# Front phase opening: block-0 RMS statistics, warm-up activations and the spread of inverse roots through split matmuls

A Trainium2 kernel in raw Bass, reviewed for correctness before it was run.

## The reference

~~~python
import math
import jax, jax.numpy as jnp
from jax import lax
import numpy as np
D_MODEL = 1024
BATCH = 1
SEQ = 2048
DEPTH = 2
GRID_W = 64
CTX_LEN = 256
N_MIXERS = 2
N_A = (DEPTH + 1) // 2
N_B = DEPTH // 2
N_HEADS = 8
NOPE_DIM = 128
ROPE_DIM = 64
V_DIM = 128
Q_LORA = 384
KV_LORA = 256
ATTN_W = N_HEADS * V_DIM
MLA_IN = Q_LORA + KV_LORA + ROPE_DIM + ATTN_W
ROPE_BASE = 10000.0
Q_BLOCK = 128
CONV_W = D_MODEL
CONV_K = 31
CONV_PAD = CONV_K // 2
EPS = 1e-6
kernel_name = "hybrid_mla_conformer_prefix_dit"
def rms_norm(x, g):
    xf = x.astype(jnp.float32)
    y = xf * lax.rsqrt(jnp.mean(xf * xf, axis=-1, keepdims=True) + EPS)
    return (y * g.astype(jnp.float32)).astype(x.dtype)
def layer_norm(x, g, b):
    xf = x.astype(jnp.float32)
    mu = jnp.mean(xf, axis=-1, keepdims=True)
    var = jnp.mean(jnp.square(xf - mu), axis=-1, keepdims=True)
    y = (xf - mu) * lax.rsqrt(var + EPS)
    return (y * g.astype(jnp.float32) + b.astype(jnp.float32)).astype(x.dtype)
def axial_rope_tables(n_tokens, dtype):
    rows_n = n_tokens // GRID_W
    rows = jnp.repeat(jnp.arange(rows_n, dtype=jnp.float32), GRID_W)
    cols = jnp.tile(jnp.arange(GRID_W, dtype=jnp.float32), rows_n)
    half = ROPE_DIM // 2
    freqs = 1.0 / (ROPE_BASE ** (jnp.arange(0, half, 2, dtype=jnp.float32) / half))
    ang_r = rows[:, None] * freqs[None, :]
    ang_c = cols[:, None] * freqs[None, :]
    return tuple(t.astype(dtype) for t in (jnp.cos(ang_r), jnp.sin(ang_r), jnp.cos(ang_c), jnp.sin(ang_c)))
def _rotate(x, cos, sin):
    x1, x2 = jnp.split(x, 2, axis=-1)
    return jnp.concatenate([x1 * cos - x2 * sin, x1 * sin + x2 * cos], axis=-1)
def rope_2d(x, tables):
    cr, sr, cc, sc = tables
    xr, xc = jnp.split(x, 2, axis=-1)
    return jnp.concatenate([_rotate(xr, cr, sr), _rotate(xc, cc, sc)], axis=-1)
def mla_qkv(h, w_in, g_q, w_uq, g_kv, w_ukv, tables):
    b, l, _ = h.shape
    u = h @ w_in
    cq, ckv, kr, gate = jnp.split(u, [Q_LORA, Q_LORA + KV_LORA, Q_LORA + KV_LORA + ROPE_DIM], axis=-1)
    q = (rms_norm(cq, g_q) @ w_uq).reshape(b, l, N_HEADS, NOPE_DIM + ROPE_DIM).transpose(0, 2, 1, 3)
    kv = (rms_norm(ckv, g_kv) @ w_ukv).reshape(b, l, N_HEADS, NOPE_DIM + V_DIM).transpose(0, 2, 1, 3)
    k_nope, v = jnp.split(kv, [NOPE_DIM], axis=-1)
    q_nope, q_rope = jnp.split(q, [NOPE_DIM], axis=-1)
    if tables is not None:
        q_rope = rope_2d(q_rope, tables)
        kr = rope_2d(kr, tables)
    k_rope = jnp.broadcast_to(kr[:, None], (b, N_HEADS, l, ROPE_DIM))
    q = jnp.concatenate([q_nope, q_rope], axis=-1)
    k = jnp.concatenate([k_nope, k_rope], axis=-1)
    return q, k, v, gate
def block_attention(q, k, v):
    b, h, lq, dq = q.shape
    dv = v.shape[-1]
    nb = lq // Q_BLOCK
    scale = 1.0 / math.sqrt(dq)
    qb = q.reshape(b, h, nb, Q_BLOCK, dq).transpose(2, 0, 1, 3, 4)
    def one_block(qi):
        s = jnp.einsum('bhqd,bhkd->bhqk', qi, k).astype(jnp.float32) * scale
        p = jax.nn.softmax(s, axis=-1).astype(v.dtype)
        return jnp.einsum('bhqk,bhkd->bhqd', p, v)
    o = lax.map(one_block, qb)
    return o.transpose(1, 0, 3, 2, 4).reshape(b, lq, h * dv)
def conformer_conv_branch(h, w_in, w_dw, b_dw, g_ln, b_ln, w_o):
    a, bgl, g = jnp.split(h @ w_in, 3, axis=-1)
    u = a * jax.nn.sigmoid(bgl)
    u = lax.conv_general_dilated(u, w_dw, window_strides=(1,), padding=[(CONV_PAD, CONV_PAD)],
                                 dimension_numbers=('NWC', 'WIO', 'NWC'),
                                 feature_group_count=CONV_W) + b_dw
    u = jax.nn.silu(layer_norm(u, g_ln, b_ln)) * jax.nn.silu(g)
    return u @ w_o
def setup_inputs(seed: int = 0) -> dict:
    key = jax.random.key(seed)
    ks = iter(jax.random.split(key, 32))
    f32 = jnp.float32
    def nrm(shape, scale):
        return jax.random.normal(next(ks), shape, f32) * scale
    d = D_MODEL
    return {
        "x": nrm((BATCH, SEQ, d), 1.0),
        "c": nrm((BATCH, d), 1.0),
        "ctx": nrm((BATCH, CTX_LEN, d), 1.0),
        "c_ctx": nrm((d,), 1.0),
        "w_mod": nrm((DEPTH, d, 3 * d), 0.3 * d ** -0.5),
        "b_mod": nrm((DEPTH, 3 * d), 0.01),
        "g_pre": 1.0 + nrm((DEPTH, d), 0.02),
        "g_post": 1.0 + nrm((DEPTH, d), 0.02),
        "mla_w_in": nrm((N_A, d, MLA_IN), d ** -0.5),
        "mla_g_q": 1.0 + nrm((N_A, Q_LORA), 0.02),
        "mla_w_uq": nrm((N_A, Q_LORA, N_HEADS * (NOPE_DIM + ROPE_DIM)), Q_LORA ** -0.5),
        "mla_g_kv": 1.0 + nrm((N_A, KV_LORA), 0.02),
        "mla_w_ukv": nrm((N_A, KV_LORA, N_HEADS * (NOPE_DIM + V_DIM)), KV_LORA ** -0.5),
        "mla_w_o": nrm((N_A, ATTN_W, d), ATTN_W ** -0.5),
        "cv_w_in": nrm((N_B, d, 3 * CONV_W), d ** -0.5),
        "cv_w_dw": nrm((N_B, CONV_K, 1, CONV_W), CONV_K ** -0.5),
        "cv_b_dw": nrm((N_B, CONV_W), 0.01),
        "cv_g_ln": 1.0 + nrm((N_B, CONV_W), 0.02),
        "cv_b_ln": nrm((N_B, CONV_W), 0.01),
        "cv_w_o": nrm((N_B, CONV_W, d), CONV_W ** -0.5),
    }
def reference(x, c, ctx, c_ctx, w_mod, b_mod, g_pre, g_post,
              mla_w_in, mla_g_q, mla_w_uq, mla_g_kv, mla_w_ukv, mla_w_o,
              cv_w_in, cv_w_dw, cv_b_dw, cv_g_ln, cv_b_ln, cv_w_o):
    b, s, d = x.shape
    tables = axial_rope_tables(s, x.dtype)
    sc = jax.nn.silu(c)
    sc_ctx = jax.nn.silu(c_ctx)
    for i in range(DEPTH):
        last = i == DEPTH - 1
        j = i // N_MIXERS
        shift_x, scale_x, gate_x = jnp.split((sc @ w_mod[i] + b_mod[i])[:, None, :], 3, axis=-1)
        shift_c, scale_c, gate_c = jnp.split(sc_ctx @ w_mod[i] + b_mod[i], 3, axis=-1)
        hx = rms_norm(x, g_pre[i]) * (1.0 + scale_x) + shift_x
        hc = rms_norm(ctx, g_pre[i]) * (1.0 + scale_c) + shift_c
        if i % N_MIXERS == 0:
            qx, kx, vx, gx = mla_qkv(hx, mla_w_in[j], mla_g_q[j], mla_w_uq[j], mla_g_kv[j], mla_w_ukv[j], tables)
            qc, kc, vc, gc = mla_qkv(hc, mla_w_in[j], mla_g_q[j], mla_w_uq[j], mla_g_kv[j], mla_w_ukv[j], None)
            ox = block_attention(qx, jnp.concatenate([kx, kc], axis=2), jnp.concatenate([vx, vc], axis=2))
            yx = (ox * jax.nn.silu(gx)) @ mla_w_o[j]
            if not last:
                oc = block_attention(qc, kc, vc)
                yc = (oc * jax.nn.silu(gc)) @ mla_w_o[j]
        else:
            yx = conformer_conv_branch(hx, cv_w_in[j], cv_w_dw[j], cv_b_dw[j], cv_g_ln[j], cv_b_ln[j], cv_w_o[j])
            if not last:
                yc = conformer_conv_branch(hc, cv_w_in[j], cv_w_dw[j], cv_b_dw[j], cv_g_ln[j], cv_b_ln[j], cv_w_o[j])
        x = x + gate_x * rms_norm(yx, g_post[i])
        if not last:
            ctx = ctx + gate_c * rms_norm(yc, g_post[i])
    return x
_drawn_inputs = setup_inputs
def setup_inputs(seed=0):
    import zlib
    import numpy as np
    out = dict(_drawn_inputs(seed))
    spreads = {}
    factors = {'ctx': 5.01,
     'c_ctx': 3.106,
     'b_mod': 3.262,
     'g_pre': 8.0,
     'g_post': 8.0,
     'mla_g_q': 8.0,
     'mla_g_kv': 8.0,
     'cv_b_dw': 46.778,
     'cv_g_ln': 35.909,
     'cv_b_ln': 64.0}
    for name, (base, spread) in spreads.items():
        noise = np.random.default_rng([zlib.crc32(name.encode()), seed]).standard_normal(out[name].shape)
        drawn = base * np.exp(spread * noise) if base else spread * noise
        out[name] = __import__('jax').numpy.asarray(drawn.astype(out[name].dtype))
    for name, factor in factors.items():
        out[name] = (out[name] * factor).astype(out[name].dtype)
    return out
~~~

## The kernel before

This version passed the check below.

Parts that the change does not touch are left out, as marked.

~~~python
import itertools
from contextlib import ExitStack
import numpy as np
import concourse.bass as bass
from concourse import mybir
F32 = mybir.dt.float32
F32R = mybir.dt.float32r
ALU = mybir.AluOpType
ACT = mybir.ActivationFunctionType
AXX = mybir.AxisListType.X
P = 128
D = 1024
KD = D // P
SEQ, CTX = 2048, 256
TOK = SEQ + CTX
BLK = 512
NBLK = SEQ // BLK
HEADS, NOPE, ROPE, VDIM = 8, 128, 64, 128
QL, KVL = 384, 256
KQ, KKV = QL // P, KVL // P
CONV_K, PAD = 31, 15
PHASES = 8
CCH = P // PHASES
NCOL = SEQ // PHASES
OFFS = 5
EPS = 1e-6
GRID_W = 64
SCALE = (NOPE + ROPE) ** -0.5
NKT = TOK // P
NCHUNK = 5
MOD_TILES = 2 * 3 * KD
MOD_FIRST = 2 * KD
MOD_LATER = MOD_TILES - MOD_FIRST
def chunk(c):
    return slice(c * BLK, min((c + 1) * BLK, TOK))
class Chain:
    def __init__(self, eng, sem, base=0):
        self.eng, self.sem, self.base, self.n = eng, sem, base, 0
    def __call__(self, ins):
        self.n += 1
        ins.then_inc(self.sem, 1)
        self.eng.wait_ge(self.sem, self.base + self.n)
class Net:
    def __init__(self, nc, stack):
        self.nc, self.stack = nc, stack
    def sem(self, name):
        return self.nc.alloc_semaphore(name=name)
    def sems(self, name, n):
        return [self.sem(f"{name}{i}") for i in range(n)]
CW_HOME = 194560
HOMES = (0, 1, 3, 2)
FIRST_WEIGHTS, FIRST_LOWS, FIRST_HIGHS = 209152, (73728, 145408), (167936, 49152)
FIRST_BLOCKS, SPLIT_BLOCKS = (1, 3, 0, 2), (3, 0, 2, 1)
FIRST_DONE = (KD - 1, 3)
FIRST_HOME = 110592
TAPPED = (0, 2, 4)
LOAD_AT = ((0, 8), (2, 8), (4, 9))
TURN_AT = ((2, 8, 9), (4, 9, 10), (6, 7, 9))
SUM_AT = ((3, 1), (5, 1), (7, 0))
TAP_RUNS = (((0, 10), (2, 6)), ((2, 11), (4, 7)), ((4, 11), (6, 5)))
STEP_LIST = [(g, s) for g in range(KD) for s in range({6: 10, 7: 8}.get(g, 12))]
# ... lines 62 to 65 left out
TAP_STEPS = [x for run in TAP_RUNS for x in spread(*run)]
FIRST_BYTES = 16 * TOK + 40 * BLK
def placed(nc, name, shape, dtype, at):
    with ExitStack() as st:
        if at:
            st.enter_context(nc.sbuf_tensor("to_" + name, [P, at // 4], F32))
        return st.enter_context(nc.sbuf_tensor(name, shape, dtype))
def load_first(nc, net, sp, pieces):
    for x in pieces:
        if x < 2 * NCHUNK:
            dst, src, sem = ((net.kr_raw, net.kr, net.s_krin), (net.k_raw, net.kn[0], net.s_k1))[x // NCHUNK]
            sp.dma_start(dst[:, chunk(x % NCHUNK)], src[:, chunk(x % NCHUNK)]).then_inc(sem, 16)
        elif x == 2 * NCHUNK:
            sp.dma_start(net.qst[:, 0], net.qn[0, :, 0:BLK]).then_inc(net.s_q[0], 16)
# ... lines 80 to 94 left out
def first_low(nc, net, dve, step):
    if step == 0:
        dve.wait_ge(net.s_krhi, 1)
        nc.vector.tensor_tensor(net.krlo[:], net.kr_raw[:], net.krhi[:].bitcast(F32), ALU.subtract).then_inc(net.s_kr, 1)
    if step == 1:
        for c in range(NCHUNK):
            dve.wait_ge(net.s_khi, c + 1)
            nc.vector.tensor_tensor(net.klo[:, chunk(c)], net.k_raw[:, chunk(c)], net.khi[:, chunk(c)].bitcast(F32),
                                    ALU.subtract).then_inc(net.s_klo, 1)
    if step == 2:
        dve.wait_ge(net.s_qhi, 2)
        nc.vector.tensor_tensor(net.qlo[:, 0], net.qst[:, 0], net.qhi[:, 0].bitcast(F32), ALU.subtract)
        nc.vector.tensor_tensor(net.qr_hl[ROPE:P, 0], net.qrst[ROPE:P, 0], net.qr_hl[ROPE:P, 0].bitcast(F32),
                                ALU.subtract).then_inc(net.s_qlo, 1)
def load_heads(nc, net, sp, p):
    sp.dma_start(net.o_raw[:, p % 2], net.og[:, :, p * NCOL:(p + 1) * NCOL].rearrange("k p n -> p k n")
# ... lines 111 to 114 left out
def heads_low(nc, net, dve, p):
    dve.wait_ge(net.s_ohi, p + 1)
    nc.vector.tensor_tensor(net.o_lo[:, p % 2], net.o_raw[:, p % 2], net.o_hi[:, p % 2].bitcast(F32),
                            ALU.subtract).then_inc(net.s_olo, 1)
def w_o0_high(nc, net, act, k):
    act.wait_ge(net.s_w0[k], 16)
    nc.scalar.activation(net.w0hi[:, k], net.w0raw[:, k], ACT.Copy).then_inc(net.s_w0hi, 1)
def w_o0_low(nc, net, dve, k):
    dve.wait_ge(net.s_w0hi, k + 1)
    nc.vector.tensor_tensor(net.w0lo[:, k], net.w0raw[:, k], net.w0hi[:, k].bitcast(F32),
                            ALU.subtract).then_inc(net.s_w0lo, 1)
def first_tile(halves, k):
    return halves[k // (KD // 2)][:, k % (KD // 2)]
def first_step(nc, net, out, side, k):
    c = slice(k * P, (k + 1) * P)
    return split3(nc, out, net.first_whi[:, side, c], net.first_wlo[:, side, c], first_tile(net.first_hi, k),
                  first_tile(net.first_lo, k), k == 0, k == KD - 1)
def root_mean(nc, net, out, sums, n):
    return nc.scalar.activation(out, sums, ACT.Sqrt, scale=1.0 / n, bias=net.eps[:])
def split3(nc, out, whi, wlo, xhi, xlo, first, last):
# ... lines 135 to 142 left out
RAWS, GATES, QS, KEYS, VALS = (tuple(f"{n}{i}" for i in range(k)) for n, k in (("R", 6), ("G", 8), ("U", 6), ("K", 2), ("V", 2)))
CHUNKS = RAWS + GATES + QS + KEYS + VALS
FIRST = ("R3", "R4", "R0", "R1", "R2", "R5", "G0", "G1")
SLICES = tuple(f"S{k}" for k in range(KD))
ORDERS = [SLICES + tuple("G2 G3 G4 G5 K0 K1 V0 V1 U0 G6 U1 U2 U3 U4 G7 U5".split())]
ORDERS += [tuple("R3 R4 R5 R0 R1 R2 G0 G1 K0 G2 K1 G3 V0 G4 V1 U0 G5 U1 U2 U3 U4 G6 U5 G7".split())] * (NBLK - 2)
ORDERS += [tuple("R3 R4 R5 R0 R1 R2 G0 C3 C4 C5 G1 G2 G3 K0 K1 V0 V1 U0 U1 G4 U2 U3 G5 U4 U5 G6 G7".split())]
OPENING = {"rope_in": "S6", "cols": SLICES[1:] + ("G2",), "rows": SLICES[3:7], "x_root": "G3", "x_store": "G4", "x_spread": "G5",
           "scaled": ("K1", "V0", "V1", "G6", "U2", "U3", "U4", "G7"), "kv_sum": "G2", "kv_root": "G3", "kv_split": "G4",
           "q_sum": "G3", "q_root": "G4", "q_split": "K0", "k_rope": "G3"}
MIDDLE = {"rope_in": "R3", "cols": ("R3", "R4", "R5", "R0", "R1", "R2", "G0", "G1"), "rows": ("R3", "R4", "R5", "R0"),
          "x_root": "R1", "x_store": "R2", "x_spread": "G0", "scaled": ("G1", "K0", "G2", "K1", "G3", "V0", "G4", "V1"),
          "kv_sum": "R1", "kv_root": "R2", "kv_split": "G0", "q_sum": "G1", "q_root": "K0", "q_split": "G2", "k_rope": "G0"}
CLOSING = {**MIDDLE, "cols": (), "rows": (), "x_root": "", "x_store": "", "x_spread": "", "scaled": ("R3", "R4", "R5", "R0"),
           "q_sum": "C3", "q_root": "C4", "q_split": "C5"}
STEPS = [OPENING] + [MIDDLE] * (NBLK - 2) + [CLOSING]
CTX_COLS_AT, CTX_ROWS_AT = ("U3", "U4", "G6", "G7"), ("U1", "U2")
FIRST_LOADS = {"U0": (0, 1), "U1": (2, 3), "G4": (4, 5, 6), "U2": (7, 8), "U3": (9, 10, 11, 12)}
FIRST_AT = ("G5", "U5", "G6")
SHUFFLE = [(i + ROPE // 4) % (ROPE // 2) for i in range(ROPE // 2)]
def front(nc, net):
    R = BLK // P
    MR = 7
    hid = [(net.x, b * BLK, R, 0) for b in range(NBLK)] + [(net.ctx, 0, CTX // P, 1)]
    cols = [(net.x_cols, b * BLK, BLK) for b in range(NBLK)] + [(net.ctx_cols, 0, CTX)]
    LAST = NBLK - 1
    seq = [(t, n) for t in range(NBLK) for n in ORDERS[t]]
    NG = len(seq)
# ... lines 171 to 194 left out
    NOB, NROPES = sum(in_ob), sum(by_dve)
# ... lines 196 to 199 left out
    with nc.cleanup_on_exit(), ExitStack() as st:
        sb = lambda n, s, d=F32: st.enter_context(nc.sbuf_tensor("fr_" + n, s, d))
# ... lines 202 to 212 left out
        wmod2 = sb("w_mod", [P, 2, D])
        hhi, hlo = (h0hi, h1hi), (h0lo, h1lo)
        raw = lat[:, 0:6 * BLK].rearrange("p (m n) -> p m n", m=6)
        xn = lat[:, 6 * BLK:11 * BLK].rearrange("p (m n) -> p m n", m=5)
        ssum = lat[:, 11 * BLK:12 * BLK]
        sum_hi, sum_lo, ones_r = (sb(n, [P, w], F32R) for n, w in (("sum_hi", BLK), ("sum_lo", BLK), ("ones_r", P)))
        wmod1 = lat.rearrange("p (r n) -> p r n", r=MR)
        rawc = sb("rawc", [P, 3, CTX])
        xhi, xlo = sb("xhi", [P, 5, BLK], F32R), sb("xlo", [P, 5, BLK], F32R)
        cond = [wmod2[:, 1], placed(nc, "fr_cond", [P, D], F32, 0)]
        chi, clo = sb("chi", [P, KKV, CTX], F32R), sb("clo", [P, KKV, CTX], F32R)
        cs = sb("cs", [P, 2, BLK])
        t2 = sb("t2", [P, BLK])
        rob = sb("rob", [P, 2, BLK])
        c_row = sb("c_row", [1, D])
        squared = [ob[:, 0:2], ob[:, 2:4], rs[:], rob[:]]
        msum = sb("msum", [P, MOD_FIRST, 2])
        sx, rx = sb("sx", [P, R]), sb("rx", [P, R])
        gq, gkv = sb("gq", [P, KQ]), sb("gkv", [P, KKV])
        wst2 = sb("w2", [P, D])
        ps = net.ps
        SUM = ps[:, 4:6]
        spread_roots = ps[:, 2]
        s_xc = net.sems("fr_x_cols_in", KD)
        s_mw, s_w = net.sems("fr_mod_in", MOD_FIRST), net.sems("fr_w_in", 3)
        s_st, s_rst = net.s_st, net.sems("fr_rstored", 2)
        s_c, s_again = net.sems("fr_c_in", 2), net.sems("fr_mod_again", 2)
        (s_small, s_gains, s_csilu, s_mdot, s_mod, s_amul, s_add, s_whi, s_wlo, s_ss, s_rt, s_rx, s_slice, s_h,
         s_hhi, s_hlo, s_out, s_eva, s_evd, s_sq, s_ssum, s_sum, s_root, s_rinv, s_xn, s_xhi, s_xlo, s_cs, s_rob,
         s_rope, s_kr, s_krot, s_const, s_xr, s_rxst, s_rxin, s_xsq, s_xadd, s_xroot, s_xinv) = (net.sem("fr_" + n) for n in (
             "small", "gains", "csilu", "mod_dot", "mod", "amul", "add", "whi", "wlo", "ss", "rt", "rx", "slice",
             "h", "hhi", "hlo", "out", "eva", "evd", "sq", "ssum", "sum", "root", "rinv", "xn", "xhi", "xlo", "cs_in",
             "rob", "rope", "kr_stored", "kr_read", "const", "x_rows_in", "x_roots_stored", "x_roots_in",
             "x_squared", "x_added", "x_root", "x_inverse"))
        mod, amul, cc = net.mod, net.amul, net.cc
        block = st.enter_context(nc.Block())
        SMALL = 4 * 16
# ... lines 250 to 269 left out
        def _(sp):
            def load_x(b, k):
                src, n, w = cols[b]
                if b:
                    sp.wait_ge(s_h, (b - 1) * KD + k + 1)
                sp.dma_start(xc[:, k, 0:w], src[k, :, n:n + w]).then_inc(s_xc[k], 16)
            def load_rows(b, r):
                src, n, tiles, _ = hid[b]
# ... lines 278 to 287 left out
            def load_roots(b):
                w = width(b)
                sp.wait_ge(s_rxst, 16 * b)
                sp.wait_ge(s_h, b * KD)
                sp.dma_start(rsx[:, 0:w], net.x_roots[b:b + 1, 0:w].to_broadcast([P, w])).then_inc(s_rxin, 16)
            def load_w(g):
                name = seq[g][1]
# ... lines 295 to 303 left out
            for r in range(KD // 2):
                sp.dma_start(xc[:, 2 * r:2 * r + 2], net.x_first[:, 2 * r:2 * r + 2]).then_inc(s_xc[r], 16)
            for k in range(3):
                load_mod(k)
# ... lines 308 to 336 left out
            for g, (t, name) in enumerate(seq):
# ... lines 338 to 342 left out
                if g == 3:
                    load_rows(1, 0)
                    sp.dma_start(cond[1][:], net.c_rows[1:2, :].to_broadcast([P, D])).then_inc(s_c[1], 16)
                    for dst, src in ((net.gpost, net.g_post), (net.phase, net.phase_in), (gq, net.g_q), (gkv, net.g_kv)):
                        sp.dma_start(dst[:], src).then_inc(s_gains, 16)
# ... lines 348 to 380 left out
                if t == LAST and name == "U0":
                    stored = ob_of[out_at(t, "K1")]
                    for k in range(4):
                        sp.wait_ge(s_st[k], 16 * len(range(k, stored, 4)))
                    for u in (5 * (t - 1), 5 * t):
                        sp.wait_ge(s_rst[u % 2], 16 * (u // 2 + 1))
                    sp.wait_ge(s_kr, 16)
                if t == LAST and name in FIRST_LOADS:
                    load_first(nc, net, sp, FIRST_LOADS[name])
            stores(NG - 1)
            net.front_stores = [16 * len(range(k, NOB, 4)) for k in range(4)]
            for k in range(2):
                sp.wait_ge(s_rst[k], 16 * len(range(k, NROPES + NBLK, 2)))
            sp.wait_ge(s_kr, 16)
        @block.tensor
        def _(pe):
            def block_sum():
                pe.wait_ge(s_c[0], 16)
                for half in range(2):
                    mm = nc.tensor.matmul(ps[:, half], net.ones[0:1, :], c_row[:, half * BLK:(half + 1) * BLK], start=True,
                                          stop=True)
                mm.then_inc(s_xroot, 1)
                pe.wait_ge(s_xadd, 3)
                for j in range(R):
                    nc.tensor.matmul(ps[:, R + j, 0:1], squared[0][:, 0, j * P:(j + 1) * P], net.ones[:, 0:1], start=True,
                                     stop=False)
                pe.wait_ge(s_xadd, 4)
                for j in range(R):
                    mm = nc.tensor.matmul(ps[:, R + j, 0:1], t2[:, j * P:(j + 1) * P], net.ones[:, 0:1], start=False, stop=True)
                mm.then_inc(s_xroot, 1)
                pe.wait_ge(s_xinv, 2)
                nc.tensor.matmul(spread_roots, net.ones[:], t2[:], start=True, stop=True).then_inc(s_xroot, 1)
            def first_slice(k, ws):
                w = lambda side, o: side[:, ws, o * P:(o + 1) * P]
                outputs = range(len(FIRST))
                pe.wait_ge(s_whi, k + 1)
                pe.wait_ge(s_hhi, k + 1)
                if k == 0:
                    pe.wait_ge(s_csilu, 1)
                for o in outputs:
                    if k == 0 and o == 2:
                        pe.wait_ge(s_xinv, 3)
                    nc.tensor.matmul(ps[:, o], w(whi, o), h0hi[:, k], start=k == 0, stop=False)
                pe.wait_ge(s_wlo, k + 1)
                if k < KD - 1:
                    for o in outputs:
                        nc.tensor.matmul(ps[:, o], w(wlo, o), h0hi[:, k], start=False, stop=False)
                    pe.wait_ge(s_hlo, k + 1)
                    for o in outputs:
                        mm = nc.tensor.matmul(ps[:, o], w(whi, o), h0lo[:, k], start=False, stop=False)
                    mm.then_inc(s_slice, 1)
                    return
                pe.wait_ge(s_hlo, k + 1)
                for o in outputs:
                    nc.tensor.matmul(ps[:, o], w(wlo, o), h0hi[:, k], start=False, stop=False)
                    nc.tensor.matmul(ps[:, o], w(whi, o), h0lo[:, k], start=False, stop=True).then_inc(s_out, 1)
            def column_sum(t, which):
                n = norm_of(t, which)
                w = parts(which)[2]
                pe.wait_ge(s_ssum, n + 1)
# ... lines 441 to 444 left out
                if which == "c":
                    nc.tensor.matmul(SUM[:, n % 2, 0:w], net.ones[:], ssum[:, 0:w], start=True, stop=True).then_inc(s_sum, 1)
                    return
                nc.tensor.matmul(SUM[:, n % 2, 0:w], ones_r[:], sum_hi[:, 0:w], start=True, stop=False)
                nc.tensor.matmul(SUM[:, n % 2, 0:w], ones_r[:], sum_lo[:, 0:w], start=False, stop=True).then_inc(s_sum, 1)
            pe.wait_ge(s_const, 3)
            block_sum()
            for g, (t, name) in enumerate(seq):
# ... lines 453 to 459 left out
                for o, (kind, i, e, w, ctx) in enumerate(outs[g], first_out[g]):
# ... lines 461 to 481 left out
                    else:
                        kc, x0 = (KKV, KV0) if kind == "key" else (KQ, 0)
                        for k in range(kc):
                            c = slice((e * kc + k) * P, (e * kc + k + 1) * P)
                            a, b = (chi[:, k], clo[:, k]) if ctx else (xhi[:, x0 + k], xlo[:, x0 + k])
                            mm = split3(nc, out, whi[:, ws, c], wlo[:, ws, c], a, b, k == 0, k == kc - 1)
                    mm.then_inc(s_out, 1)
                if name == STEPS[t]["kv_sum"]:
                    column_sum(t, "kv")
# ... lines 491 to 495 left out
        def _(act):
            def block_squares(r):
                act.wait_ge(s_xc[r], 16)
                nc.scalar.activation(squared[r], xc[:, 2 * r:2 * r + 2], ACT.Square).then_inc(s_xsq, 1)
            def squares(b, r):
                i = R * (b - 1) + r
                act.wait_ge(s_xr, 16 * (i + 1))
                nc.scalar.activation(xr[:], xr[:], ACT.Square, accum_out=sx[:, r:r + 1]).then_inc(s_ss, 1)
            def root_x(b):
                tiles = hid[b][2]
                act.wait_ge(s_ss, R * (b - 1) + tiles)
                if b > 1:
                    act.wait_ge(s_rxst, 16 * (b - 1))
                root_mean(nc, net, rx[:, 0:tiles], sx[:, 0:tiles], D).then_inc(s_rt, 1)
            def w_high(g):
                n = width_of(seq[g][1])
# ... lines 512 to 526 left out
            def square(t, which):
# ... lines 528 to 532 left out
                else:
# ... lines 534 to 536 left out
                    src = raw[:, x0:x0 + kc]
                nc.scalar.activation(xn[:, x0:x0 + kc, 0:w], src, ACT.Square).then_inc(s_sq, 1)
            def root(t, which):
                n, (_, kc, w) = norm_of(t, which), parts(which)
                act.wait_ge(s_sum, n + 1)
                if n >= 2:
                    act.wait_ge(s_xn, done_parts(t, which) - (2 if which == "q" else 3))
                root_mean(nc, net, rs[:, n % 2, 0:w], SUM[:, n % 2, 0:w], kc * P).then_inc(s_root, 1)
            def latent_high(t, which):
                x0, kc, w = parts(which)
                d = done_parts(t, which)
                if t and which != "c":
                    act.wait_ge(s_out, first_out[start_of[t]])
                for k in range(kc):
                    act.wait_ge(s_xn, d + k + 1)
                    dst = chi[:, k] if which == "c" else xhi[:, x0 + k]
                    nc.scalar.activation(dst, xn[:, x0 + k, 0:w], ACT.Copy).then_inc(s_xhi, 1)
            act.dma_start(c_row[:], net.c_rows[0:1, :]).then_inc(s_c[0], 16)
            for dst, src in ((cc, net.c_cols), (net.bm, net.b_mod), (net.gpre, net.g_pre), (net.ident, net.ident_in)):
                act.dma_start(dst[:], src).then_inc(s_small, 16)
            act.wait_ge(s_xroot, 1)
            nc.scalar.activation(cond[0], ps[:, 0:2].rearrange("p a n -> p (a n)"), ACT.Silu).then_inc(s_csilu, 1)
            for r in range(KD // 2):
                block_squares(r)
            act.wait_ge(s_small, SMALL)
            nc.scalar.activation(cc[:], cc[:], ACT.Silu).then_inc(s_csilu, 1)
            act.wait_ge(s_const, 2)
            nc.scalar.activation(sx[:, 0:1], net.eps[:], ACT.Sqrt).then_inc(s_const, 1)
            act.wait_ge(s_const, 4)
            act.wait_ge(s_xroot, 2)
            root_mean(nc, net, sx[:], ps[:, R:2 * R, 0], D).then_inc(s_xroot, 1)
            w_high(0)
            hidden_high(0, 0)
            nc.scalar.activation(rsx[:], spread_roots, ACT.Copy).then_inc(s_xinv, 1)
            w_high(1)
            for g, (t, name) in enumerate(seq):
                at = STEPS[t]
                if g + 2 < NG:
                    w_high(g + 2)
                if g < KD - 1:
                    hidden_high(0, g + 1)
                if name in at["rows"]:
                    squares(t + 1, at["rows"].index(name))
                if name == at["x_root"]:
                    root_x(t + 1)
                if t == LAST - 1:
                    if name in CTX_ROWS_AT:
                        squares(t + 2, CTX_ROWS_AT.index(name))
                    if name == "U4":
                        root_x(t + 2)
# ... lines 587 to 626 left out
                            act.wait_ge(s_st[b % 4], 16 * (b // 4))
                        dst, func = ob[:, b % 4, 0:w], ACT.Silu if kind == "G" else ACT.Copy
                    nc.scalar.activation(dst, ps[:, o if o < KD else o % 4, 0:w], func).then_inc(s_eva, 1)
                    if t == 0 and (kind, i) == ("R", 4):
                        square(t, "kv")
                    if t == 0 and (kind, i) == ("R", 2):
                        square(t, "q")
                if t == 0 and name == "G4":
                    act.wait_ge(s_c[1], 16)
                    nc.scalar.activation(cond[1][:], cond[1][:], ACT.Silu).then_inc(s_csilu, 1)
        @block.vector
        def _(dve):
            def inverse(b):
                tiles = hid[b][2]
                dve.wait_ge(s_rt, b)
                nc.vector.reciprocal(rx[:, 0:tiles], rx[:, 0:tiles]).then_inc(s_rx, 1)
            def block_statistics():
                add = lambda out, x, y: nc.vector.tensor_tensor(out, x, y, ALU.add).then_inc(s_xadd, 1)
                total = squared[0]
                for r in (1, 2):
                    dve.wait_ge(s_xsq, r + 1)
                    if r == 2:
                        dve.wait_ge(s_xadd, 1)
                    add(total, total, squared[r])
                dve.wait_ge(s_xadd, 2)
                add(total[:, 0], total[:, 0], total[:, 1])
                dve.wait_ge(s_xsq, KD // 2)
                add(t2[:], squared[3][:, 0], squared[3][:, 1])
            def block_inverse():
                dve.wait_ge(s_xroot, 3)
                nc.vector.reciprocal(rx[:], sx[:]).then_inc(s_xinv, 1)
                dve.wait_ge(s_xinv, 1)
                nc.vector.tensor_tensor(t2.rearrange("p (j n) -> p j n", j=R), net.ident[:].unsqueeze(1).to_broadcast([P, R, P]),
                                        rx[:].unsqueeze(2).to_broadcast([P, R, P]), ALU.mult).then_inc(s_xinv, 1)
            def scaled(b, k):
                s, n, w = hid[b][3], b * KD + k, width(b)
                if b == 0:
                    dve.wait_ge(s_xc[k // 2], 16)
                else:
                    dve.wait_ge(s_xc[k], 16 * (b + (k < KD // 2)))
                if k == 0 and b:
                    dve.wait_ge(s_rxin, 16 * b)
                    if s:
                        dve.wait_ge(s_amul, KD + 1)
                if b == 0:
                    dve.wait_ge(s_amul, k + 1)
                if n == 0:
                    dve.wait_ge(s_xroot, 4)
                if n == 1:
                    dve.wait_ge(s_xinv, 3)
                if n >= 2:
                    dve.wait_ge(s_hlo, n - 1)
                nc.vector.scalar_tensor_tensor(out=tmp[:, n % 2, 0:w], in0=xc[:, k, 0:w], scalar=amul[:, 0, k, s:s + 1],
                                               in1=rsx[:, 0:w] if n else spread_roots, op0=ALU.mult, op1=ALU.mult).then_inc(s_h, 1)
            def hidden_low(b, k):
                s, n, w = hid[b][3], b * KD + k, width(b)
                dve.wait_ge(s_hhi, n + 1)
                nc.vector.scalar_tensor_tensor(out=hlo[b % 2][:, k, 0:w], in0=tmp[:, n % 2, 0:w], scalar=mod[:, k, s:s + 1],
                                               in1=hhi[b % 2][:, k, 0:w].bitcast(F32), op0=ALU.add,
                                               op1=ALU.subtract).then_inc(s_hlo, 1)
            def w_low(g):
                n = width_of(seq[g][1])
                dve.wait_ge(s_whi, g + 1)
                nc.vector.tensor_tensor(wlo[:, g % 3, 0:n], w_slot(g)[:, 0:n], whi[:, g % 3, 0:n].bitcast(F32),
                                        ALU.subtract).then_inc(s_wlo, 1)
            def square_sum(t, which):
                n, (x0, kc, w) = norm_of(t, which), parts(which)
                dve.wait_ge(s_sq, n + 1)
# ... lines 695 to 697 left out
                if which == "c":
                    add.then_inc(s_ssum, 1)
                    return
                add.then_inc(s_add, 1)
                before = 2 * n + sum(norm_of(u, "q") < n for u in range(NBLK))
                dve.wait_ge(s_add, before + 1)
                if kc == 3:
                    nc.vector.tensor_tensor(ssum[:, 0:w], ssum[:, 0:w], xn[:, x0 + 2, 0:w], ALU.add).then_inc(s_add, 1)
                    dve.wait_ge(s_add, before + 2)
                nc.vector.tensor_copy(sum_hi[:, 0:w], ssum[:, 0:w]).then_inc(s_add, 1)
                dve.wait_ge(s_add, before + kc)
                nc.vector.tensor_tensor(sum_lo[:, 0:w], ssum[:, 0:w], sum_hi[:, 0:w].bitcast(F32), ALU.subtract
# ... lines 710 to 722 left out
            def latent_low(t, which):
                x0, kc, w = parts(which)
                d = done_parts(t, which)
                for k in range(kc):
                    dve.wait_ge(s_xhi, d + k + 1)
                    hi, lo = (chi[:, k], clo[:, k]) if which == "c" else (xhi[:, x0 + k], xlo[:, x0 + k])
                    nc.vector.tensor_tensor(lo, xn[:, x0 + k, 0:w], hi.bitcast(F32), ALU.subtract).then_inc(s_xlo, 1)
            def rotate(u, src, read):
                if u >= 2:
                    dve.wait_ge(s_rst[u % 2], 16 * (u // 2))
                if u:
                    dve.wait_ge(s_rope, u)
                nc.vector.stream_shuffle(t2[:], src, SHUFFLE).then_inc(s_rob, 1)
                nc.vector.tensor_tensor(rob[:, u % 2], src, cs[:, 0], ALU.mult).then_inc(read, 1)
                dve.wait_ge(s_rob, 2 * u + 1)
                nc.vector.tensor_tensor(t2[:], t2[:], cs[:, 1], ALU.mult).then_inc(s_rob, 1)
                dve.wait_ge(s_rob, 2 * u + 2)
                nc.vector.tensor_tensor(rob[:, u % 2], rob[:, u % 2], t2[:], ALU.add).then_inc(s_rope, 1)
            def dot(i, s, w):
                nc.vector.scalar_tensor_tensor(out=w, in0=w, scalar=1.0, in1=cond[s][:, 0:D], op0=ALU.mult, op1=ALU.mult,
                                               accum_out=msum[:, i, s:s + 1]).then_inc(s_mdot, 1)
            def modulation(s, k, n):
                part = lambda a: a.rearrange("p (a k) -> p a k", a=2)[:, :, k]
                nc.vector.tensor_tensor(part(mod[:, 0:MOD_FIRST, s]), part(msum[:, :, s]), part(net.bm[:, 0:MOD_FIRST]),
                                        ALU.add).then_inc(s_mod, 1)
                dve.wait_ge(s_mod, n)
                nc.vector.scalar_tensor_tensor(out=amul[:, 0, k, s], in0=part(mod[:, 0:MOD_FIRST, s])[:, 1], scalar=1.0,
                                               in1=net.gpre[:, 0, k], op0=ALU.add, op1=ALU.mult).then_inc(s_amul, 1)
            nc.vector.memset(net.eps[:], EPS).then_inc(s_const, 1)
            nc.vector.memset(net.ones[:], 1.0).then_inc(s_const, 1)
            dve.wait_ge(s_const, 2)
            nc.vector.tensor_copy(ones_r[:], net.ones[:]).then_inc(s_const, 1)
            def first_modulation(k):
                for i in (k, KD + k):
# ... lines 757 to 836 left out
def attention(nc, net):
    QT = BLK // P
    NBH = SEQ // BLK
    PAIRS_AFTER = ((1, 2, NCHUNK - 1),) + ((1, NCHUNK - 1),) * (QT - 1)
    first_pair = [sum(len(x) for x in PAIRS_AFTER[:i]) for i in range(QT)]
    assert sum(len(x) for x in PAIRS_AFTER) == NKT // 2
    KEARLY, KHIGH = 2, 3
    RING = 4
    WO = 256
    TB = WO // P
    NT = SEQ // P
    RB = BLK // P
    WO_HIGH, WO_LOW, POOL_LOW = 7, 2, 2
    with nc.cleanup_on_exit(), ExitStack() as st:
# ... lines 851 to 858 left out
        sb = lambda n, s, d=F32: st.enter_context(nc.sbuf_tensor("at_" + n, s, d))
# ... lines 860 to 880 left out
        S, T, O = ps[:, 0:NCHUNK], ps[:, NCHUNK:NCHUNK + 2], ps[:, NCHUNK + 2]
        yo, To = ps[:, 0:6].rearrange("p (n h) c -> p n (h c)", h=2), ps[:, 6:8]
        MSTEPS = 3
        MCOL = TOK - (NCHUNK - 1) * BLK
# ... lines 885 to 898 left out
        VC = 3
        KPV = NKT // VC
        W_HIGH, O_HIGH = {1: 0, 3: 1, 5: 2, 9: 3, 11: 4, 13: 5, 15: 6}, 7
# ... lines 902 to 910 left out
        GP_AT, GPT_AT, GPT_AFTER = 11, 15, 6
# ... lines 912 to 921 left out
        LB = NBLK - 1
        WEIGHTS_AT, PARTS_AT = NT - 4, NT - 2
        HK = KD // 2
        EARLY = HK
# ... lines 926 to 963 left out
        def spread_reciprocals(sp, h, j):
# ... lines 965 to 969 left out
            sp.wait_ge(s_rlst, b * 16 + 16)
            sp.dma_start(den[:], net.rl_row[0:1, :].to_broadcast([P, BLK])).then_inc(s_den, 16)
        @block.sync
        def _(sp):
# ... lines 974 to 1033 left out
            sp.wait_ge(s_tr, HEADS * NBH * NKT)
            sp.dma_start(gpd[:], net.gp_flat[0:1, :].to_broadcast([P, D])).then_inc(s_gpd, 16)
            sp.wait_ge(s_mm, HEADS * NBH * NKT)
            for n in range(4):
# ... lines 1038 to 1070 left out
        def _(pe):
            def scores(h, j, i, c):
# ... lines 1073 to 1088 left out
                nc.tensor.matmul(out, qr[:, r, q], krhi[:, k], start=False, stop=False)
                nc.tensor.matmul(out, qr[:, r, q], krlo[:, k], start=False, stop=True).then_inc(s_qk, 1)
            def transposes(h, j, n):
                b = index(h, j)
# ... lines 1093 to 1098 left out
                for i in range(QT):
                    mm = nc.tensor.transpose(T[:, n % 2, i * P:(i + 1) * P], prob[:, j % 2, i, n * P:(n + 1) * P],
                                             net.ident[:])
                mm.then_inc(s_tr, 1)
            def values(h, j, kt):
                b = index(h, j)
# ... lines 1105 to 1115 left out
            def modulation_tile(h, j):
# ... lines 1117 to 1125 left out
                nc.tensor.matmul(macc[:, col], wmod[:, r, 0], net.ones[:, 0:1], start=True,
                                 stop=True).then_inc(s_mused, 1)
            def phase(h, j, with_scores=True):
                nh, nj = (h, j + 1) if j + 1 < NBH else (h + 1, 0)
                for i in range(QT):
                    for c in range(NCHUNK):
# ... lines 1132 to 1135 left out
                        if c in PAIRS_AFTER[i]:
                            pair(h, j, first_pair[i] + PAIRS_AFTER[i].index(c))
                            if not with_scores and first_pair[i] + PAIRS_AFTER[i].index(c) == GPT_AFTER:
                                pe.wait_ge(s_gp, 2)
                                nc.tensor.transpose(S[0:2 * KD, 0, 0:P], gp[:], net.ident[:]).then_inc(s_gpT, 1)
            def pair(h, j, p):
                for n in (2 * p, 2 * p + 1):
# ... lines 1143 to 1163 left out
            def turn(t, k):
# ... lines 1165 to 1170 left out
                for r in range(width(t) // P):
                    mm = nc.tensor.transpose(To[:, n % 2, r * P:(r + 1) * P],
                                             xn[:, t % 2 * RB + r, k * P:(k + 1) * P], net.ident[:])
                mm.then_inc(s_To, 1)
            for n in range(NT):
                pe.wait_ge(s_olo if n // TB else s_olo_first, max(1, n // TB))
# ... lines 1177 to 1186 left out
                for h in range(2):
# ... lines 1188 to 1196 left out
                    if h == 1:
                        mm.then_inc(s_y, 1)
                    t, ks = turned(n, h)
                    for k in ks:
# ... lines 1201 to 1211 left out
            for half in range(2):
                for k in range(half * HK, (half + 1) * HK):
                    mm = nc.tensor.transpose(yo[:, 2, k * P:(k + 1) * P], xn[:, (NT - 1) % (2 * RB), k * P:(k + 1) * P],
                                             net.ident[:])
                mm.then_inc(s_Tl, 1)
            for k in range(1, FIRST_DONE[1]):
                first_step(nc, net, ps[:, 1], 1, k)
        @block.scalar
        def _(act):
# ... lines 1221 to 1318 left out
            def stat(n):
                act.wait_ge(s_y, n + 1)
                if n:
                    act.wait_ge(s_sx, n)
                nc.scalar.activation(junk[:], yo[:, y_home(n)], ACT.Square, accum_out=ss[:, n:n + 1]).then_inc(s_ss, 1)
                act.wait_ge(s_ss, n + 1)
                root_mean(nc, net, rr[:, n:n + 1], ss[:, n:n + 1], D).then_inc(s_rt, 1)
            def stat_x1(n):
                act.wait_ge(s_x1, n + 1)
                act.wait_ge(s_ss, n + 1)
                nc.scalar.activation(junk[:], x1b[:, n % 2], ACT.Square, accum_out=sx[:, n:n + 1]).then_inc(s_sx, 1)
                act.wait_ge(s_sx, n + 1)
                root_mean(nc, net, rx[:, n:n + 1], sx[:, n:n + 1], D).then_inc(s_rtx, 1)
            def modulated(t, k):
                n = t * KD + k
# ... lines 1334 to 1380 left out
        def _(dve):
            def k_low(h, c):
                dve.wait_ge(s_khi, h * NCHUNK + (c + 1))
                nc.vector.tensor_tensor(klo[:, chunk(c)], kst[:, chunk(c)], khi[:, chunk(c)].bitcast(F32),
                                        ALU.subtract).then_inc(s_klo, 1)
            def v_low(h, c):
                dve.wait_ge(s_vhi, h * VC + (c + 1))
                v = slice(c * KPV, (c + 1) * KPV)
                nc.vector.tensor_tensor(vlo[:, v], vst[:, v], vhi[:, v].bitcast(F32), ALU.subtract).then_inc(s_vlo, 1)
            def q_low(h, j):
                h, j = h + j // NBH, j % NBH
# ... lines 1392 to 1394 left out
                nc.vector.tensor_tensor(qr[ROPE:P, r], qrst[ROPE:P, r], qr[ROPE:P, r].bitcast(F32),
                                        ALU.subtract).then_inc(s_qlo, 1)
            def maximum(h, j, i, c):
                t = index(h, j) * QT + i
# ... lines 1399 to 1411 left out
            def denominator(h, j, i):
                b = index(h, j)
                t = b * QT + i
                dve.wait_ge(s_exp, (t + 1) * NCHUNK)
                nc.vector.tensor_reduce(lsum[:, i % 2, 7:8], lsum[:, i % 2, 0:NCHUNK], AXX, ALU.add).then_inc(s_rl, 1)
                dve.wait_ge(s_rl, t + 1)
                nc.vector.reciprocal(rl[:, j % 2, i:i + 1], lsum[:, i % 2, 7:8]).then_inc(s_recip, 1)
# ... lines 1419 to 1585 left out
def convolution(nc, net, hhi, hlo, z0, zs, qs):
    GROUPS = D // P
    CH = P // CCH
    BY_PE = tuple(g for g in range(GROUPS) if g not in TAPPED)
    N_TAP = len(TAPPED) * CONV_K
    W = NCOL
    TB = W // P
    NB = SEQ // W
    HK = KD // 2
    PARTS = P // PHASES
    EACH = D // PARTS
    with nc.cleanup_on_exit(), ExitStack() as st:
# ... lines 1598 to 1612 left out
        sb = lambda n, s, d=F32: st.enter_context(nc.sbuf_tensor("ci_" + n, s, d))
# ... lines 1614 to 1620 left out
        HALO = OFFS // 2
# ... lines 1622 to 1653 left out
        NH = NBLK * KD
        CONST = 48
# ... lines 1656 to 1662 left out
        B, A, G, C = range(4)
# ... lines 1664 to 1671 left out
        L = GROUPS - 1
        TAIL = ((G, L - 1, 2), (G, L, 0), (C, L, 0), (C, L, 1), (G, L, 1), (C, L, 2), (C, L, 3), (C, L, 4), (G, L - 1, 3),
# ... lines 1674 to 2417 left out
def build(nc, io, out):
    with ExitStack() as stack:
        net = Net(nc, stack)
        sb = lambda n, s, d=F32: stack.enter_context(nc.sbuf_tensor(n, s, d))
        scratch = lambda n, s: nc.dram_tensor(n, s, F32, kind="Internal").ap()
# ... lines 2423 to 2432 left out
        net.ps = stack.enter_context(nc.psum_tensor("ps", [P, 8, BLK], F32))
# ... lines 2434 to 2497 left out
def constants():
# ... lines 2499 to 2510 left out
    return {"rope_tab": np.tile(tab, (1, 2, 1)), "phase": phase, "ident": np.eye(P, dtype=np.float32)}
# ... lines 2512 to 2563 left out
def kernel(**inputs):
# ... lines 2565 to 2568 left out
    io = {k: nc.dram_tensor(f"in_{k}", v.shape, F32, kind="ExternalInput").ap() for k, v in arrays.items()}
    out = nc.dram_tensor("out_x", (SEQ, D), F32, kind="ExternalOutput").ap()
# ... lines 2571 to 2574 left out
~~~

## The change

The change shortens the start of the front phase, where the inverse root mean square of the first token block is computed and broadcast over partitions. ScalarE loads the Silu table early with a dummy activation and squares the first slices before the condition row is ready. VectorE takes over one square, and TensorE folds three partial sums as each becomes available. The spread of the inverse roots becomes two float32r matmuls over a high and a low part in place of one fp32 matmul, with VectorE and ScalarE building the two diagonal operands.

~~~diff
--- before.py
+++ after.py
@@ -227,8 +227,10 @@
         c_row = sb("c_row", [1, D])
         squared = [ob[:, 0:2], ob[:, 2:4], rs[:], rob[:]]
         msum = sb("msum", [P, MOD_FIRST, 2])
         sx, rx = sb("sx", [P, R]), sb("rx", [P, R])
+        r_hi, r_lo = sb("r_hi", [P, R], F32R), sb("r_lo", [P, R])
+        s_xlow = net.sem("fr_x_low")
         gq, gkv = sb("gq", [P, KQ]), sb("gkv", [P, KKV])
         wst2 = sb("w2", [P, D])
         ps = net.ps
         SUM = ps[:, 4:6]
@@ -399,18 +401,19 @@
                 for half in range(2):
                     mm = nc.tensor.matmul(ps[:, half], net.ones[0:1, :], c_row[:, half * BLK:(half + 1) * BLK], start=True,
                                           stop=True)
                 mm.then_inc(s_xroot, 1)
-                pe.wait_ge(s_xadd, 3)
-                for j in range(R):
-                    nc.tensor.matmul(ps[:, R + j, 0:1], squared[0][:, 0, j * P:(j + 1) * P], net.ones[:, 0:1], start=True,
-                                     stop=False)
-                pe.wait_ge(s_xadd, 4)
-                for j in range(R):
-                    mm = nc.tensor.matmul(ps[:, R + j, 0:1], t2[:, j * P:(j + 1) * P], net.ones[:, 0:1], start=False, stop=True)
+                folded = ((2, squared[0][:, 0]), (3, squared[2][:, 0]), (5, t2))
+                for n, (added, sums) in enumerate(folded):
+                    pe.wait_ge(s_xadd, added)
+                    for j in range(R):
+                        mm = nc.tensor.matmul(ps[:, R + j, 0:1], sums[:, j * P:(j + 1) * P], net.ones[:, 0:1], start=n == 0,
+                                              stop=n == len(folded) - 1)
                 mm.then_inc(s_xroot, 1)
-                pe.wait_ge(s_xinv, 2)
-                nc.tensor.matmul(spread_roots, net.ones[:], t2[:], start=True, stop=True).then_inc(s_xroot, 1)
+                pe.wait_ge(s_xinv, 4)
+                nc.tensor.matmul(spread_roots, ones_r[:], sum_hi[:], start=True, stop=False)
+                pe.wait_ge(s_xlow, R)
+                nc.tensor.matmul(spread_roots, ones_r[:], sum_lo[:], start=False, stop=True).then_inc(s_xroot, 1)
             def first_slice(k, ws):
                 w = lambda side, o: side[:, ws, o * P:(o + 1) * P]
                 outputs = range(len(FIRST))
                 pe.wait_ge(s_whi, k + 1)
@@ -418,9 +421,9 @@
                 if k == 0:
                     pe.wait_ge(s_csilu, 1)
                 for o in outputs:
                     if k == 0 and o == 2:
-                        pe.wait_ge(s_xinv, 3)
+                        pe.wait_ge(s_xinv, 5)
                     nc.tensor.matmul(ps[:, o], w(whi, o), h0hi[:, k], start=k == 0, stop=False)
                 pe.wait_ge(s_wlo, k + 1)
                 if k < KD - 1:
                     for o in outputs:
@@ -553,19 +556,27 @@
                     nc.scalar.activation(dst, xn[:, x0 + k, 0:w], ACT.Copy).then_inc(s_xhi, 1)
             act.dma_start(c_row[:], net.c_rows[0:1, :]).then_inc(s_c[0], 16)
             for dst, src in ((cc, net.c_cols), (net.bm, net.b_mod), (net.gpre, net.g_pre), (net.ident, net.ident_in)):
                 act.dma_start(dst[:], src).then_inc(s_small, 16)
+            act.wait_ge(s_const, 2)
+            nc.scalar.activation(sx[:, 1:2], net.eps[:], ACT.Silu).then_inc(s_const, 1)
+            block_squares(0)
+            block_squares(1)
             act.wait_ge(s_xroot, 1)
             nc.scalar.activation(cond[0], ps[:, 0:2].rearrange("p a n -> p (a n)"), ACT.Silu).then_inc(s_csilu, 1)
-            for r in range(KD // 2):
-                block_squares(r)
+            block_squares(2)
+            act.wait_ge(s_xc[3], 16)
+            nc.scalar.activation(squared[3][:, 0], xc[:, KD - 2], ACT.Square).then_inc(s_xsq, 1)
             act.wait_ge(s_small, SMALL)
             nc.scalar.activation(cc[:], cc[:], ACT.Silu).then_inc(s_csilu, 1)
-            act.wait_ge(s_const, 2)
             nc.scalar.activation(sx[:, 0:1], net.eps[:], ACT.Sqrt).then_inc(s_const, 1)
-            act.wait_ge(s_const, 4)
+            act.wait_ge(s_const, 5)
             act.wait_ge(s_xroot, 2)
             root_mean(nc, net, sx[:], ps[:, R:2 * R, 0], D).then_inc(s_xroot, 1)
+            act.wait_ge(s_xinv, 3)
+            for j in range(R):
+                nc.scalar.activation(sum_lo[:, j * P:(j + 1) * P], net.ident[:], ACT.Identity,
+                                     scale=r_lo[:, j:j + 1]).then_inc(s_xlow, 1)
             w_high(0)
             hidden_high(0, 0)
             nc.scalar.activation(rsx[:], spread_roots, ACT.Copy).then_inc(s_xinv, 1)
             w_high(1)
@@ -641,24 +652,29 @@
                 dve.wait_ge(s_rt, b)
                 nc.vector.reciprocal(rx[:, 0:tiles], rx[:, 0:tiles]).then_inc(s_rx, 1)
             def block_statistics():
                 add = lambda out, x, y: nc.vector.tensor_tensor(out, x, y, ALU.add).then_inc(s_xadd, 1)
-                total = squared[0]
-                for r in (1, 2):
-                    dve.wait_ge(s_xsq, r + 1)
-                    if r == 2:
-                        dve.wait_ge(s_xadd, 1)
-                    add(total, total, squared[r])
-                dve.wait_ge(s_xadd, 2)
-                add(total[:, 0], total[:, 0], total[:, 1])
-                dve.wait_ge(s_xsq, KD // 2)
+                dve.wait_ge(s_xsq, 2)
+                add(squared[0], squared[0], squared[1])
+                dve.wait_ge(s_xadd, 1)
+                add(squared[0][:, 0], squared[0][:, 0], squared[0][:, 1])
+                dve.wait_ge(s_xsq, 3)
+                add(squared[2][:, 0], squared[2][:, 0], squared[2][:, 1])
+                dve.wait_ge(s_xc[3], 16)
+                nc.vector.tensor_tensor(squared[3][:, 1], xc[:, KD - 1], xc[:, KD - 1], ALU.mult).then_inc(s_xadd, 1)
+                dve.wait_ge(s_xadd, 4)
+                dve.wait_ge(s_xsq, 4)
                 add(t2[:], squared[3][:, 0], squared[3][:, 1])
             def block_inverse():
                 dve.wait_ge(s_xroot, 3)
                 nc.vector.reciprocal(rx[:], sx[:]).then_inc(s_xinv, 1)
                 dve.wait_ge(s_xinv, 1)
-                nc.vector.tensor_tensor(t2.rearrange("p (j n) -> p j n", j=R), net.ident[:].unsqueeze(1).to_broadcast([P, R, P]),
-                                        rx[:].unsqueeze(2).to_broadcast([P, R, P]), ALU.mult).then_inc(s_xinv, 1)
+                nc.vector.tensor_copy(r_hi[:], rx[:]).then_inc(s_xinv, 1)
+                dve.wait_ge(s_xinv, 2)
+                nc.vector.tensor_tensor(r_lo[:], rx[:], r_hi[:].bitcast(F32), ALU.subtract).then_inc(s_xinv, 1)
+                nc.vector.tensor_tensor(sum_hi.rearrange("p (j n) -> p j n", j=R),
+                                        net.ident[:].unsqueeze(1).to_broadcast([P, R, P]),
+                                        r_hi[:].bitcast(F32).unsqueeze(2).to_broadcast([P, R, P]), ALU.mult).then_inc(s_xinv, 1)
             def scaled(b, k):
                 s, n, w = hid[b][3], b * KD + k, width(b)
                 if b == 0:
                     dve.wait_ge(s_xc[k // 2], 16)
@@ -672,9 +688,9 @@
                     dve.wait_ge(s_amul, k + 1)
                 if n == 0:
                     dve.wait_ge(s_xroot, 4)
                 if n == 1:
-                    dve.wait_ge(s_xinv, 3)
+                    dve.wait_ge(s_xinv, 5)
                 if n >= 2:
                     dve.wait_ge(s_hlo, n - 1)
                 nc.vector.scalar_tensor_tensor(out=tmp[:, n % 2, 0:w], in0=xc[:, k, 0:w], scalar=amul[:, 0, k, s:s + 1],
                                                in1=rsx[:, 0:w] if n else spread_roots, op0=ALU.mult, op1=ALU.mult).then_inc(s_h, 1)
~~~

## The check

The check is the build for the chip, then a run in the instruction-level simulator with its race detector on. The run must end, and the outputs must be finite and agree with the reference within bounds. The ways it can end:

A. it passes
B. a data race: two accesses to the same memory (SBUF, PSUM or DRAM) that nothing orders, a PSUM bank conflict among them
C. a semaphore race: a wait that different increments can meet, or an increment or clear that is not ordered with a wait and can change what the wait sees
D. deadlock or hang: instructions wait on each other for ever, whether the build finds the cycle, the simulator stops, or the run times out
E. NaN or inf turns up in an output or on the way
F. wrong values: finite, but they differ from the reference by more than the check allows
G. a read of memory that was never written or still holds another tile's data, or an access out of bounds
H. the build refuses the kernel: no space, an operand or instruction that the hardware rules do not allow, or a check of the builder such as low-precision accumulation
I. the chip stops the program with an error

## The review, before the run

The renumbered semaphores come first, because the change moves increments between engines.

**`s_xadd`.** Only VectorE increments it: sum of squares 0 and 1 (1), its fold (2), fold of `squared[2]` (3), the product into `squared[3][:, 1]` (4), `t2` (5). TensorE waits for 2, 3 and 5 in `folded`, which match. `s_xsq` still totals 4, all from ScalarE, and the waits for 2, 3 and 4 match. Safe.

**`s_xinv`.** VectorE gives 1 (reciprocal), 2 (`r_hi`), 3 (`r_lo`) and 4 (`sum_hi`). ScalarE gives 5 with the `rsx` copy. That copy follows `hidden_high(0, 0)`, whose input is the `scaled(0, 0)` result; `scaled(0, 0)` waits for `s_xroot` 4, which TensorE raises after its wait for `s_xinv` 4. The increments are therefore ordered. The waits for 3, 4 and 5 each have one meaning. Safe.

**`s_xroot`.** PE 1, PE 2, ACT 3, PE 4, each behind the previous one. Safe.

**`s_xlow`.** Four ScalarE increments, one wait for `R` = 4. Safe.

**`s_const`.** VectorE increments it for `eps` (1) and `ones` (2), waits for 2, then increments it for the `ones_r` copy. Before the change, ScalarE's only increment was the Sqrt warm-up. That sat behind `act.wait_ge(s_xroot, 1)`, and TensorE raises `s_xroot` only after `pe.wait_ge(s_const, 3)`. So the third increment could only be `ones_r`.

Now `nc.scalar.activation(sx[:, 1:2], net.eps[:], ACT.Silu).then_inc(s_const, 1)` follows only `act.wait_ge(s_const, 2)`. Once the count is 2, two increments are free to arrive in either order: `ones_r` from VectorE and the Silu from ScalarE. TensorE still has `pe.wait_ge(s_const, 3)`. Either increment meets that wait, and the Silu increment is not ordered with the wait at all.

The final `act.wait_ge(s_const, 5)` needs all five increments, so it is unambiguous. The wait for 3 is not.

The data are probably sound despite this. The first matmuls read only `net.ones`, complete at 2. `ones_r` is first read after `s_xinv` 4, which VectorE raises after the copy. The fault is thus in the semaphore's meaning, and values would likely be right. A detector that checks which increments can satisfy a wait should still report it. This is the place that deserves the least trust.

**Buffers.**
- `sum_hi` and `sum_lo` are rewritten by `square_sum` on VectorE only after `scaled(0, 0)` has waited for `s_xroot` 4, when both matmuls have finished.
- `squared[2]` (`rs`) is now read by TensorE. ScalarE writes `rs` again only after it has waited for `s_xroot` 2.
- `t2` and `squared[3]` are covered by the same chain.
- In `sx`, the two dummy writes are complete at `s_const` 5, before `root_mean` overwrites all of `sx`.
- `xc[:, KD - 1]` is read by VectorE, and its reload waits for `s_h`, which VectorE increments later.

**PSUM.** Each of banks 4 to 7 holds one accumulation, with start on the first round and stop on the third. Bank 2 is rewritten in `first_slice` after `s_xinv` 5. Banks 0 and 1 stay guarded by `s_csilu`. Safe.

**Deadlock.** ScalarE now waits for `s_xinv` 3 before `w_high(0)`. This hangs only if VectorE runs `w_low(0)` before `block_inverse`; that order is in lines not shown, and it seems unlikely.

**Rules and numerics.** Both float32r operands are written as float32r. `r_hi` times the identity is exact, and `r_lo` carries the remainder. Identity with a `[P, 1]` scale is an ordinary activation. The extra SBUF is 32 bytes per partition before any padding; it comes after the overlaid `cond[1]`, so that overlay with `chi` and `clo` is unchanged.

Chances: A 0.10, B 0.03, C 0.77, D 0.04, E 0.01, F 0.01, G 0.01, H 0.03, I 0.00.

Forecast: C

## The result

The version failed with a semaphore race.

~~~text
SemaphoreRace: Activation (I-3527) increments semaphore 208:fr_const from 3 to 4 and is not ordered after PE (I-774)'s wait for it >= 3, which can be met by DVE (I-4576) (incremented it to 3) and also by this update: on hardware the wait may pass after either.
~~~

## The repair

A later version passed the same check. Against the failing version:

~~~diff
--- before.py
+++ after.py
@@ -223,19 +223,19 @@
         chi, clo = sb("chi", [P, KKV, CTX], F32R), sb("clo", [P, KKV, CTX], F32R)
         cs = sb("cs", [P, 2, BLK])
         t2 = sb("t2", [P, BLK])
         rob = sb("rob", [P, 2, BLK])
         c_row = sb("c_row", [1, D])
         squared = [ob[:, 0:2], ob[:, 2:4], rs[:], rob[:]]
         msum = sb("msum", [P, MOD_FIRST, 2])
         sx, rx = sb("sx", [P, R]), sb("rx", [P, R])
         r_hi, r_lo = sb("r_hi", [P, R], F32R), sb("r_lo", [P, R])
-        s_xlow = net.sem("fr_x_low")
+        s_xlow, s_warm = net.sem("fr_x_low"), net.sem("fr_warm")
         gq, gkv = sb("gq", [P, KQ]), sb("gkv", [P, KKV])
         wst2 = sb("w2", [P, D])
         ps = net.ps
         SUM = ps[:, 4:6]
         spread_roots = ps[:, 2]
         s_xc = net.sems("fr_x_cols_in", KD)
         s_mw, s_w = net.sems("fr_mod_in", MOD_FIRST), net.sems("fr_w_in", 3)
         s_st, s_rst = net.s_st, net.sems("fr_rstored", 2)
         s_c, s_again = net.sems("fr_c_in", 2), net.sems("fr_mod_again", 2)
@@ -552,30 +552,30 @@
                     act.wait_ge(s_out, first_out[start_of[t]])
                 for k in range(kc):
                     act.wait_ge(s_xn, d + k + 1)
                     dst = chi[:, k] if which == "c" else xhi[:, x0 + k]
                     nc.scalar.activation(dst, xn[:, x0 + k, 0:w], ACT.Copy).then_inc(s_xhi, 1)
             act.dma_start(c_row[:], net.c_rows[0:1, :]).then_inc(s_c[0], 16)
             for dst, src in ((cc, net.c_cols), (net.bm, net.b_mod), (net.gpre, net.g_pre), (net.ident, net.ident_in)):
                 act.dma_start(dst[:], src).then_inc(s_small, 16)
             act.wait_ge(s_const, 2)
-            nc.scalar.activation(sx[:, 1:2], net.eps[:], ACT.Silu).then_inc(s_const, 1)
+            nc.scalar.activation(sx[:, 1:2], net.eps[:], ACT.Silu).then_inc(s_warm, 1)
             block_squares(0)
             block_squares(1)
             act.wait_ge(s_xroot, 1)
             nc.scalar.activation(cond[0], ps[:, 0:2].rearrange("p a n -> p (a n)"), ACT.Silu).then_inc(s_csilu, 1)
             block_squares(2)
             act.wait_ge(s_xc[3], 16)
             nc.scalar.activation(squared[3][:, 0], xc[:, KD - 2], ACT.Square).then_inc(s_xsq, 1)
             act.wait_ge(s_small, SMALL)
             nc.scalar.activation(cc[:], cc[:], ACT.Silu).then_inc(s_csilu, 1)
-            nc.scalar.activation(sx[:, 0:1], net.eps[:], ACT.Sqrt).then_inc(s_const, 1)
-            act.wait_ge(s_const, 5)
+            nc.scalar.activation(sx[:, 0:1], net.eps[:], ACT.Sqrt).then_inc(s_warm, 1)
+            act.wait_ge(s_warm, 2)
             act.wait_ge(s_xroot, 2)
             root_mean(nc, net, sx[:], ps[:, R:2 * R, 0], D).then_inc(s_xroot, 1)
             act.wait_ge(s_xinv, 3)
             for j in range(R):
                 nc.scalar.activation(sum_lo[:, j * P:(j + 1) * P], net.ident[:], ACT.Identity,
                                      scale=r_lo[:, j:j + 1]).then_inc(s_xlow, 1)
             w_high(0)
             hidden_high(0, 0)
             nc.scalar.activation(rsx[:], spread_roots, ACT.Copy).then_inc(s_xinv, 1)
~~~

## Which parts matter

Each of these was run through the same check:

- only the part of the repair at lines 232 to 232 (from `s_xlow = net.sem("fr_x_low")`) of the failing version: failed with a semaphore race, as before
- the repair without its part at lines 561 to 561 (from `nc.scalar.activation(sx[:, 1:2], net.eps[:], ACT.Silu).then_inc(s_cons`) of the failing version: failed with a semaphore race, as before
- the repair without its part at lines 571 to 572 (from `nc.scalar.activation(sx[:, 0:1], net.eps[:], ACT.Sqrt).then_inc(s_cons`) of the failing version: deadlocked ("DeadlockException: Deadlock detected! / simulate(): machine quiescent with 15 timeline(s) still parked — deadlock: /   core 0 I-3542: parked on SemWait { wait: SyncWait { sync_type: semaphore, id: 209, ant_name: Some("fr_const"), wait_mode: sem_ge_imm, wait_value: Some(5), wait_reg: None }, receive_overhead_ns: 4 }")

## Why

**The fault.** The semaphore `s_const` (named `fr_const`) counts several steps made by two engines. VectorE raises it for `net.eps` and `net.ones`, waits for 2, then raises it again with `nc.vector.tensor_copy(ones_r[:], net.ones[:]).then_inc(s_const, 1)`. TensorE begins with `pe.wait_ge(s_const, 3)`, meant to say that `ones_r` is done.

The change put a new ScalarE increment early: `nc.scalar.activation(sx[:, 1:2], net.eps[:], ACT.Silu).then_inc(s_const, 1)`. The only wait on `s_const` in front of it is `act.wait_ge(s_const, 2)`. From a count of 2, two unordered increments are therefore possible, the `ones_r` copy and the Silu. Either takes the count to 3 and releases TensorE.

In the reported run VectorE arrived first and took the count to 3. ScalarE then took it "from 3 to 4". Nothing orders that update after TensorE's wait, and it could have met the wait itself, which is what the message says.

The ScalarE instruction named must be the Silu. The other ScalarE increment of `s_const` is the Sqrt warm-up, which stands behind `act.wait_ge(s_xroot, 1)`. TensorE raises `s_xroot` to 1 in `block_sum()`, after its wait for 3, so the Sqrt is ordered after that wait. This also explains why the version before passed: the Sqrt was then ScalarE's only increment of `s_const`.

**The repair.** Three pieces belong together:

- A new semaphore, `s_warm`, is allocated.
- The Silu increments `s_warm`. This removes the race: the only increment that can take `s_const` from 2 to 3 is now the `ones_r` copy.
- The Sqrt also increments `s_warm`, and `act.wait_ge(s_const, 5)` becomes `act.wait_ge(s_warm, 2)`. ScalarE still waits for both dummy writes to `sx` before `root_mean` overwrites `sx[:]`.

The runs of parts agree. The allocation alone leaves the race. The repair without the Silu line still races, so the Silu's increment is the cause.

Without the last piece, `s_const` receives three increments from VectorE and one from the Sqrt, so it stops at 4. In ScalarE's code the wait for 5 stands after the Sqrt, and no later increment exists to serve it. The tool shows that wait parked on `fr_const` with `wait_value: Some(5)`. The last piece is thus not part of the race. It is needed because moving the Silu away changes the count.

This is a cure and not a silencing. The wait for 3 regains a single meaning, and the ordering of `sx` is kept under a semaphore that only ScalarE raises. Another edit would give the Silu its own semaphore, leave the Sqrt on `s_const`, wait for 4 there, and wait for 1 on the new one (not run).

**No part in it.** The new `s_xadd` and `s_xinv` numbering, the three folded sums, the float32r matmuls and `s_xlow` are unchanged in the version that passed.

**Not settled.** The repair without the Silu line should also starve `act.wait_ge(s_warm, 2)`, which would get only one increment. The run reports the race only. No run shows the opposite order, with the Silu releasing TensorE first.

## On a chip

By the code shown, only the checker objects: if the Silu released TensorE early, the matmuls that follow read `net.ones`, already complete at count 2. The first read of `ones_r` is behind `s_xinv` 4, hence behind `s_xroot` 3, which ScalarE raises only after `act.wait_ge(s_const, 5)`, and that needs all five increments. No chip run was shown.

## The review in hindsight

The review was right. The deciding step was to compare what stood in front of ScalarE's increments of `s_const` before and after the change. It saw that the old Sqrt was behind `act.wait_ge(s_xroot, 1)`, which TensorE raises only after its own wait for 3, while the new Silu "follows only `act.wait_ge(s_const, 2)`". From there it named both increments that could meet the wait, and the tool reported that pair.

It also kept the semaphore's meaning apart from the data, and chose the semaphore race over a data race or wrong values.

It closed `ones_r` with "`s_xinv` 4, which VectorE raises after the copy", which rests on program order within one engine. Another chain goes through `act.wait_ge(s_const, 5)` and `s_xroot` 3. The conclusion does not change.

## What to carry to other kernels

When an instruction with an increment is added or moved earlier on one engine, list every wait on that semaphore and ask which increments can now bring it to each value. Here ScalarE's old increment of the shared semaphore raised no ambiguity because a second chain, through `s_xroot`, placed it after TensorE's wait. A warm-up instruction is better given its own semaphore, and every later total on the old one must be recounted, because a wait left at the old total may never end, as in the third run of parts.
